# A change to a kernel

A Trainium2 kernel in Tile. Each change is traced through the code before it is run; then its result is given, and at the end why.

## The inputs

From the reference program:

~~~python
D_MODEL = 1024
BATCH = 1
SEQ = 256
DEPTH = 2
HEAD_DIM = 64
ROPE_THETA = 10000.0
Q_BLOCK = 128
LN_EPS = 1e-5
NSA_HEADS = 8
NSA_KV_HEADS = 2
NSA_GROUP = NSA_HEADS // NSA_KV_HEADS
CMP_BLOCK = 32
CMP_STRIDE = 16
CMP_HIDDEN = 2 * HEAD_DIM
SLC_BLOCK = 64
SLC_TOPN = 16
WINDOW = 512
FORCE_BONUS = 1.0e4
MOBA_HEADS = 8
MOBA_BLOCK = 256
MOBA_TOPK = 3
MOBA_Q_BLOCK = 32
SB_HEADS = 16
N_GROUPS = 4
EXPERTS_PER_GROUP = 4
N_EXPERTS = N_GROUPS * EXPERTS_PER_GROUP
TOPK_IN_GROUP = 2
EXPERT_HIDDEN = 256
DEEPNORM_ALPHA = float((2 * DEPTH) ** 0.25)
DEEPNORM_BETA = float((8 * DEPTH) ** -0.25)
N_EVEN = (DEPTH + 1) // 2
N_ODD = DEPTH // 2
NSA_Q_W = NSA_HEADS * HEAD_DIM
NSA_KV_W = NSA_KV_HEADS * HEAD_DIM
NSA_GATE_W = 3 * NSA_HEADS
MOBA_W = MOBA_HEADS * HEAD_DIM
EVEN_WIDTHS = (NSA_Q_W, NSA_KV_W, NSA_KV_W, NSA_KV_W, NSA_KV_W, NSA_KV_W, NSA_KV_W,
               NSA_GATE_W, MOBA_W, MOBA_W, MOBA_W)
EVEN_IN_W = sum(EVEN_WIDTHS)
EVEN_OUT_W = NSA_Q_W + MOBA_W
~~~

The reference program's inputs, by name, type and shape:

~~~text
x: float32 [1, 256, 1024]
positions: int32 [1, 256]
ab_w_in: float32 [1, 1024, 2840]
ab_w_out: float32 [1, 1024, 1024]
nsa_cmp_pos_k: float32 [1, 32, 64]
nsa_cmp_pos_v: float32 [1, 32, 64]
nsa_cmp_w1_k: float32 [1, 2048, 128]
nsa_cmp_w2_k: float32 [1, 128, 64]
nsa_cmp_w1_v: float32 [1, 2048, 128]
nsa_cmp_w2_v: float32 [1, 128, 64]
sb_w_in: float32 [1, 1024, 3072]
sb_w_out: float32 [1, 1024, 1024]
ln_mix_g: float32 [2, 1024]
ln_mix_b: float32 [2, 1024]
ln_ffn_g: float32 [2, 1024]
ln_ffn_b: float32 [2, 1024]
moe_w_grp: float32 [2, 1024, 4]
moe_b_grp: float32 [2, 4]
moe_w_rt: float32 [2, 4, 1024, 4]
moe_b_rt: float32 [2, 4, 4]
moe_w_gate: float32 [2, 16, 1024, 256]
moe_w_up: float32 [2, 16, 1024, 256]
moe_w_down: float32 [2, 16, 256, 1024]
~~~

## The kernel

This version passes the check below. Parts that the changes do not touch are left out, as marked.

~~~python
from contextlib import ExitStack, contextmanager, nullcontext
import numpy as np
import concourse.bass as bass
import concourse.tile as tile
from concourse import mybir
from concourse.bass import ds
from concourse._compat import with_exitstack
F32 = mybir.dt.float32
F32R = mybir.dt.float32r
BF16 = mybir.dt.bfloat16
I32 = mybir.dt.int32
AF = mybir.ActivationFunctionType
OP = mybir.AluOpType
AX = mybir.AxisListType
S, D, NT, NCH = 256, 1024, 2, 8
# ... lines 16 to 28 left out
def trunk(ctx, tc, io):
    nc = tc.nc
    V, A, PE, G, SP = nc.vector, nc.scalar, nc.tensor, nc.gpsimd, nc.sync
# ... lines 32 to 34 left out
    wk = ctx.enter_context(tc.tile_pool(name="wk", bufs=1))
    sm = ctx.enter_context(tc.tile_pool(name="sm", bufs=2))
    pacc = ctx.enter_context(tc.tile_pool(name="pacc", bufs=4, space=PS))
    cur = {}
    last = {}
# ... lines 40 to 45 left out
    def acc():
        return pacc.tile([128, 512], F32, name="acc", tag="acc")
    def pmt():
        return cur["pm"].tile([128, 512], F32, name="pmt", tag="m", bufs=cur["mb"])
    def pst():
        return cur["pm"].tile([128, 512], F32, name="pst", tag="s", bufs=2)
    def xbuf(shape, dt, name):
        return wk.tile(shape, dt, name=name, tag="xbuf")
    def chunks(w):
        return w.rearrange("p (c n) -> p c n", c=NCH)
    def load_block(src, n=512, pieces=1):
        w = wtile("wb")[:, 0:NCH * n].rearrange("p (c n) -> p c n", c=NCH)
        k = NCH // pieces
# ... lines 59 to 67 left out
    wr = cst.tile([128, 2, NCH, 32], F32, name="wr")
    w2 = cst.tile([128, 2, HD], F32, name="w2")
    lnT = cst.tile([128, 2, NCH, 2], F32, name="lnT")
# ... lines 71 to 104 left out
    before = cst.tile([128, 4, 4], BF16, name="before")
    V.tensor_scalar(before, ij, 0.0, None, op0=OP.is_lt)
# ... lines 107 to 135 left out
        for cc in (c1, c2, c3):
            V.scalar_tensor_tensor(ang, kk, -cc, ang, op0=OP.mult, op1=OP.add)
        V.tensor_scalar(ang[:, :, 0:32], ang[:, :, 0:32], float(np.float32(np.pi / 2)), None, op0=OP.add)
        lim = 3.1415925
        V.tensor_scalar(ang, ang, lim, -lim, op0=OP.min, op1=OP.max)
        sc = sm.tile([128, NT, 64], F32, name="sincos", tag="kk", bufs=1)
        A.activation(sc, ang, AF.Sin)
        act_set("natural_log_exp_and_others")
        for r, f in ((0, 1.0), (1, HD ** -0.5)):
            for h in range(2):
                V.tensor_scalar(COS[:, r, :, h * 32:h * 32 + 32], sc[:, :, 0:32], f, None, op0=OP.mult)
                V.tensor_scalar(SIN[:, r, :, h * 32:h * 32 + 32], sc[:, :, 32:64], f if h else -f, None, op0=OP.mult)
    bsw = cst.tile([128, 2, 2, 20], F32, name="bsw")
    def router_consts():
        for l in range(2):
            p = pmt()
            for c in range(NCH):
                PE.matmul(p[0:2, 0:20], lnT[:, l, c], wr[:, l, c, 0:20], start=(c == 0), stop=(c == NCH - 1))
            rows = sm.tile([2, 20], F32, name="rrow")
            V.tensor_copy(rows, p[0:2, 0:20])
            for i in range(2):
                PE.matmul(p[:, 32 + 32 * i:52 + 32 * i], identf[0:2, i:i + 1].to_broadcast([2, 128]), rows, start=True, stop=True)
            V.tensor_tensor(bsw[:, l, 0], p[:, 32:52], bsw[:, l, 0], OP.add)
            V.tensor_copy(bsw[:, l, 1], p[:, 64:84])
            V.tensor_tensor(wr[:, l], wr[:, l], lnT[:, l, :, 1:2].to_broadcast([128, NCH, 32]), OP.mult)
    def split(dst_h, dst_l, src):
        A.activation(dst_h, src, AF.Copy)
        if len(src.shape) == 3 and src.shape[1] == 2:
            for i in range(2):
                V.tensor_tensor(dst_l[:, i], src[:, i], dst_h[:, i].bitcast(F32), OP.subtract)
        elif len(src.shape) == 2 and src.shape[1] > 512:
            for i in range(0, src.shape[1], 512):
                V.tensor_tensor(dst_l[:, i:i + 512], src[:, i:i + 512], dst_h[:, i:i + 512].bitcast(F32), OP.subtract)
        else:
            last["lo"] = V.tensor_tensor(dst_l, src, dst_h.bitcast(F32), OP.subtract).ins
    def split_w(pp, wv, cq, n, fine=False):
        wh = pp.tile([128, 2, 512], F32R, name="wh", tag="wh", bufs=3)
        wl = pp.tile([128, 2, 512], F32R, name="wl", tag="wl", bufs=3)
        if fine:
            for c in range(2):
                split(wh[:, c, 0:n], wl[:, c, 0:n], wv[:, 2 * cq + c])
        else:
            split(wh[:, :, 0:n], wl[:, :, 0:n], wv[:, 2 * cq:2 * cq + 2, :])
        return wh, wl
    def proj_nat(pp, wv, n, xh, xl, fine=False, between=None):
        a = [acc(), acc()]
        for cq in range(4):
            wh, wl = split_w(pp, wv, cq, n, fine and cq == 0)
            for t in range(NT):
                ts = slice(t * 128, t * 128 + 128)
                for c in range(2):
                    cc = 2 * cq + c
                    PE.matmul(a[t][:, :n], xh[:, cc, ts], wh[:, c, :n], start=(cc == 0), stop=False)
                    PE.matmul(a[t][:, :n], xl[:, cc, ts], wh[:, c, :n], start=False, stop=False)
                    PE.matmul(a[t][:, :n], xh[:, cc, ts], wl[:, c, :n], start=False, stop=(cc == NCH - 1))
            if between:
                between(cq)
        return a
    def room_ahead(name):
        return wp.tile([128, 4096], F32R, name=name, tag="w").rearrange("p (c n) -> p c n", c=NCH)
    def split_ahead_hi(w, wh, cqs):
# ... lines 197 to 219 stand in the diff
            wh, wl = split_w(pp, wv, cq, 512)
            for f in range(4):
                o = a[f // 2][:, (f % 2) * 256:(f % 2) * 256 + 256]
                fs = slice(f * 128, f * 128 + 128)
                for c in range(2):
                    cc = 2 * cq + c
                    PE.matmul(o, wh[:, c, fs], xh[:, cc], start=(cc == 0 and f % 2 == 0), stop=False, skip_group_check=True)
                    PE.matmul(o, wh[:, c, fs], xl[:, cc], start=False, stop=False, skip_group_check=True)
                    PE.matmul(o, wl[:, c, fs], xh[:, cc], start=False, stop=(cc == NCH - 1), skip_group_check=True)
            if between:
                between(cq)
        return a
    def proj_T_half(pp, wv, f2, xh, xl, between=None):
        a = acc()
        for k in range(2):
            wh, wl = (pp.tile([128, 2, 512], F32R, name=n, tag=n, bufs=3).rearrange("p a (b n) -> p (a b) n", b=2) for n in ("wh", "wl"))
            w = wv[:, 4 * k:4 * k + 4, f2 * 256:f2 * 256 + 256]
            A.activation(wh, w, AF.Copy)
            for i in range(0, 4, 2):
                V.tensor_tensor(wl[:, i:i + 2], w[:, i:i + 2], wh[:, i:i + 2].bitcast(F32), OP.subtract)
            for f in range(2):
                o = a[:, f * 256:f * 256 + 256]
                fs = slice(f * 128, f * 128 + 128)
                for c in range(4):
                    cc = 4 * k + c
                    PE.matmul(o, wh[:, c, fs], xh[:, cc], start=(cc == 0 and f == 0), stop=False, skip_group_check=True)
                    PE.matmul(o, wh[:, c, fs], xl[:, cc], start=False, stop=False, skip_group_check=True)
                    PE.matmul(o, wl[:, c, fs], xh[:, cc], start=False, stop=(cc == NCH - 1), skip_group_check=True)
            if between:
                between(k)
        return a
    def rope(dst, a, nh, t, isq):
        src = a.rearrange("p (h d) -> p h d", d=HD)
        cb = COS[:, isq, t, :]
        sb = SIN[:, isq, t, :]
        tmp = cur["pp"].tile([128, 8, HD], F32, name="ropetmp", tag="ropetmp", bufs=2)
        V.tensor_tensor(dst, src, cb.unsqueeze(1).to_broadcast([128, nh, HD]), OP.mult)
        V.tensor_tensor(tmp[:, :nh, 0:32], src[:, :, 32:64], sb[:, 0:32].unsqueeze(1).to_broadcast([128, nh, 32]), OP.mult)
        V.tensor_tensor(tmp[:, :nh, 32:64], src[:, :, 0:32], sb[:, 32:64].unsqueeze(1).to_broadcast([128, nh, 32]), OP.mult)
        V.tensor_tensor(dst, dst, tmp[:, :nh], OP.add)
    def transp4(srcs, dst, pool=None, dve=False):
        p = pool() if pool else pmt()
        for i, s_ in enumerate(srcs):
            last["T"] = PE.transpose(p[:, i * 128:i * 128 + 128], s_, identf).ins
        pv = p[:, :len(srcs) * 128].rearrange("p (n q) -> p n q", q=128)
        if isinstance(dst, tuple):
            split(dst[0], dst[1], pv)
        elif dve:
            last["C"] = V.tensor_copy(dst, pv).ins
        else:
            A.activation(dst, pv, AF.Copy)
    def keep_warm(n, src, pool):
        p = pool()
        for _ in range(n):
            PE.matmul(p[:, 0:256], identf, src.to_broadcast([128, 256]), start=True, stop=True)
    def load_ln(i, gb):
        for v, src in ((gb[:, 0], io["lng"]), (gb[:, 1], io["lnb"])):
            SP.dma_start(v, src[i:i + 1].to_broadcast([128, D]))
        return gb
    @contextmanager
    def after_ln():
        with tc.issue_after(last["A"]), tc.issue_after(last["V"]):
            yield
    def ln_sum(r, accs):
# ... lines 284 to 287 left out
        last["m"] = V.tensor_scalar(st[:, 2:3], st[:, 0:1], st[:, 1:2], -1.0 / D, op0=OP.add, op1=OP.mult).ins
        return st
    def ln_rstd(r, accs, st):
        nmu, ve, rs, nt = st[:, 2:3], st[:, 3:4], st[:, 4:5], st[:, 5:6]
        for h in range(2):
            last["S"] = A.activation(accs[h], r[:, h * 512:h * 512 + 512], AF.Square, bias=nmu, accum_out=st[:, 6 + h:7 + h]).ins
# ... lines 294 to 296 left out
        last["A"] = A.activation(rs, rs, AF.Exp, scale=-0.5).ins
        V.tensor_scalar(ve, ve, -0.5, None, op0=OP.mult)
        V.scalar_tensor_tensor(nt, ve, rs, rs, op0=OP.mult, op1=OP.mult)
        last["R"] = V.tensor_scalar(rs, nt, 1.5, rs, op0=OP.add, op1=OP.mult).ins
        return rs
    def ln_tile(t, r, accs, gb, u, done, warm=0, gap=None):
        gt, bt = gb[:, 0], gb[:, 1]
        with tc.issue_after(last["V"] if t else last["lo"]):
            st = ln_sum(r, accs)
        if warm:
            keep_warm(warm, st[:, 2:3], pmt)
        with (tc.issue_after(last["lo"]) if t else nullcontext()):
            last["u"] = V.scalar_tensor_tensor(u, r, st[:, 2:3], gt, op0=OP.add, op1=OP.mult).ins
        rs = ln_rstd(r, accs, st)
        if gap:
            gap()
        for h in range(2):
            hs = slice(h * 512, h * 512 + 512)
            last["V"] = V.scalar_tensor_tensor(r[:, hs], u[:, hs], rs, bt[:, hs], op0=OP.mult, op1=OP.add).ins
            done(h)
    def wo_split(wo, xo, c):
        wh, wl = xo[0][:, c % 4], xo[1][:, c % 4]
        split(wh, wl, wo[c // 4][:, c % 4])
        return wh, wl
    def out_proj(a, oc, w, t, first, last, hs_=range(2)):
        wh, wl = w
        ts = slice(t * 128, t * 128 + 128)
        for h in hs_:
            hs = slice(h * 512, h * 512 + 512)
            PE.matmul(a[t][h], oc[:, 0, ts], wh[:, hs], start=first, stop=False)
            PE.matmul(a[t][h], oc[:, 1, ts], wh[:, hs], start=False, stop=False)
            PE.matmul(a[t][h], oc[:, 0, ts], wl[:, hs], start=False, stop=last)
    def load_wo(src):
        ws = []
        for i in range(2):
            w = wtile("wo").rearrange("p (c n) -> p c n", c=4)
            SP.dma_start(w, src[i])
            ws.append(w)
        return ws
    def mk_xT_half(x, xT, t, g, pool=None, dve=False):
        cs_ = slice(4 * g, 4 * g + 4)
        ts = slice(t * 128, t * 128 + 128)
        if isinstance(xT, tuple):
            dst = xT[0][:, cs_, ts], xT[1][:, cs_, ts]
        elif isinstance(xT, list):
            dst = xT[g][:, :, ts]
        else:
            dst = xT[:, cs_, ts]
# ... lines 345 to 364 left out
    def ln_route(l, x, a, oT, wo, xo, rT, pool):
        ws = [wo_split(wo, xo, 4 + c) for c in range(4)]
        lg = sm.tile([128, NT, 20], F32, name="lg")
# ... lines 368 to 372 left out
        def logits(t):
            p = acc()
            for c in range(NCH):
# ... lines 376 to 383 left out
        def finish(t):
# ... lines 385 to 387 left out
            V.scalar_tensor_tensor(lg[:, t], q, rss[t], bsw[:, l, 0], op0=OP.mult, op1=OP.add)
# ... lines 389 to 401 left out
        with tc.issue_after(last["m"]):
            mk_xT(x, rT, 1, pool, 2)
            last["E"] = last["C"]
# ... lines 405 to 408 left out
        keep_warm(1, lg[:, 1, 0:1], pool)
        xhl = None
        if cur["sparse"]:
            xhl = xbuf([128, 2, NT, D], F32R, "xhl")
            A.activation(xhl[:, 0, 0], x[:, 0], AF.Copy)
            G.tensor_tensor(xhl[:, 1, 0], x[:, 0], xhl[:, 0, 0].bitcast(F32), OP.subtract)
        norm(1)
        return lg, xhl
    def ln_affine(x, gb):
        for t in range(NT):
            for i, op in enumerate((OP.mult, OP.add)):
                for h in range(2):
                    hs = slice(h * 512, h * 512 + 512)
                    V.tensor_tensor(x[:, t, hs], x[:, t, hs], gb[:, i, hs], op)
    def mixer0(x, after_proj):
        with psum_pool("pm0", 1) as pm, sb_pool("mix0") as wk0:
            cur["pm"] = pm
            cur["mb"] = 2
            return mixer0_(wk0, x, after_proj)
    def mixer0_(wk, x, after_proj):
        xr = wtile("xr")[:, 0:NCH * S].rearrange("p (c n) -> p c n", c=NCH)
        wv0 = wtile("wb").rearrange("p (c n) -> p c n", c=NCH)
        for k in (slice(0, 1), slice(1, 2), slice(2, 4), slice(4, 6), slice(6, 8)):
            SP.dma_start(xr[:, k], io["xT"][:, k])
            SP.dma_start(wv0[:, k], io["w0"][0][:, k])
        xhl = xbuf([128, 2, NCH, S], F32R, "xhl")
        xh, xl = xhl[:, 0], xhl[:, 1]
        for k in (slice(0, 1), slice(1, 2), slice(2, 4), slice(4, 6), slice(6, 8)):
            split(xh[:, k], xl[:, k], xr[:, k])
        rk = wk.tile([128, NT, 6, HD], F32, name="rk", tag="rk")
        vcn = wk.tile([128, NT, 128], F32, name="vcn", tag="vcn")
        kv = wk.tile([128, 4, S], F32, name="kv", tag="kmT")
# ... lines 441 to 443 left out
        qaT = wk.tile([128, 4, S], F32, name="qaT", tag="qaT")
        oT = {}
        def put_oT(c, o):
            oT[c] = wk.tile([128, 2, S], F32R, name="oT", tag="oT", bufs=6)
# ... lines 448 to 450 left out
        wv = load_block(io["w0"][1], pieces=2)
# ... lines 452 to 455 left out
        def softmax_T(scp, t, nb, PT, ptb, gate):
# ... lines 457 to 459 left out
            P = wk.tile([128, 2, S], F32, name="Pm", tag="Pm", bufs=3)
# ... lines 461 to 464 left out
            if gate is not None:
# ... lines 466 to 527 left out
        a = proj_nat(pp, wv0, 512, xh, xl, True)
# ... lines 529 to 533 left out
        wvq = load_block(io["w0"][2])
        a = proj_nat(pp, wv1, 280, xh, xl)
# ... lines 536 to 543 left out
        a = proj_nat(pp, wv, 512, xh, xl)
# ... lines 545 to 554 left out
        for kv, (src, off) in enumerate(((rk, None), (vcn, None))):
            Dt = wk.tile([128, 2, S], F32, name="Dt", tag="Dt")
# ... lines 557 to 613 left out
        for c in range(4):
            r = slice(32 * c, 32 * c + 32)
            A.activation(vcr[r, c], p[r, 0:128].rearrange("p (g d) -> p g d", g=2), AF.Copy)
        pcT = wk.tile([128, 2, S], F32, name="pcT", tag="pcT")
        scs = pmt()
        for t in range(NT):
            for p_ in range(4):
                o = (t * 4 + p_) * 32
                PE.matmul(scs[:, o:o + 32], qaT[:, p_, t * 128:t * 128 + 128], kcT.rearrange("p g n -> p (g n)"), start=True, stop=True)
        pc = wk.tile([128, 2, NT, 4, 32], F32, name="pc", tag="Dt")
        V.memset(pc, 0.0)
        s2 = sm.tile([128, 2, NT, 4, NCMP], F32, name="cs2", bufs=1)
        for hf in range(2):
            for t in range(NT):
                V.tensor_tensor(s2[:, hf, t], scs[:, t * 128:t * 128 + 128].rearrange("p (h f n) -> p h f n", f=2, n=16)[:, :, hf, 0:NCMP],
                                cmneg[:, t].unsqueeze(1).to_broadcast([128, 4, NCMP]), OP.add)
        m2 = sm.tile([128, 2, NT, 4], F32, name="cm2", bufs=1)
        V.tensor_reduce(m2, s2, AX.X, OP.max)
        s2f = s2.rearrange("p a t h n -> p (a t h) n")
        m2f = m2.rearrange("p a t h -> p (a t h)")
        V.tensor_tensor(s2f, s2f, m2f.unsqueeze(2).to_broadcast([128, 16, NCMP]), OP.subtract)
        A.activation(s2, s2, AF.Exp)
        for hf in range(2):
            V.tensor_tensor(s2[:, hf], s2[:, hf], cmok.unsqueeze(2).to_broadcast([128, NT, 4, NCMP]), OP.mult)
        V.tensor_reduce(m2, s2, AX.X, OP.add)
        V.tensor_scalar(m2, m2, 1e-30, None, op0=OP.max)
        V.reciprocal(m2, m2)
        for hf in range(2):
            V.tensor_tensor(m2[:, hf], m2[:, hf], g3[:, :, 4 * hf:4 * hf + 4, 0], OP.mult)
        for hf in range(2):
            for t in range(NT):
                V.tensor_tensor(pc[:, hf, t, :, 0:NCMP], s2[:, hf, t], m2[:, hf, t].unsqueeze(2).to_broadcast([128, 4, NCMP]), OP.mult)
        for hf in range(2):
            transp4([pc[:, hf, t].rearrange("p h n -> p (h n)") for t in range(NT)],
                    pcT[:, hf].rearrange("p (t q) -> p t q", t=NT))
        wvk = load_block(io["w0"][3])
        nsa_pair(0)
        nsa_at = {(0,2):[1],(1,0):[2],(1,2):[3]}
        for b, wv in enumerate((wvq, wvk)):
            a = proj_nat(pp, wv, 512, xh, xl, between=lambda i: [nsa_pair(p_) for p_ in nsa_at.get((b, i), ())])
            if b == 0:
                wvv = load_block(io["w0"][4])
                dT = qmT = wk.tile([128, 4, S], F32, name="qmT", tag="qmT")
            else:
                dT = kmT = wk.tile([128, 4, S], F32, name="kmT", tag="kmT")
            for t in range(NT):
                rq = pp.tile([128, 8, HD], F32, name="rq", tag="rq", bufs=2)
                rope(rq, a[t], 8, t, 1 - b)
                transp4([rq[:, 2 * i:2 * i + 2].rearrange("p h d -> p (h d)") for i in range(4)], dT[:, :, t * 128:t * 128 + 128])
        a = proj_nat(pp, wvv, 512, xh, xl)
        vm = wk.tile([128, NT, 512], F32, name="vm", tag="qaT")
        for t in range(NT):
            V.tensor_copy(vm[:, t], a[t])
        pctx.__exit__(None, None, None)
        wo = load_wo(io["wo0"])
        xol = wp.tile([128, 4096], F32R, name="xol", tag="w").rearrange("p (c n) -> p c n", c=4)
        after_proj(0)
        xo = (xbuf([128, 4, D], F32R, "xo"), xol)
        a = [[acc(), acc()] for _ in range(NT)]
        for c in range(4):
            moba_pair(c)
            w = wo_split(wo, xo, c)
            for t in range(NT):
                out_proj(a, oT[c], w, t, c == 0, False)
# ... lines 678 to 688 stand in the diff
            split(oT[c][:, 0], oT[c][:, 1], o)
        def pair(c, qT, kT, vt):
            z2 = pm.tile([128, 2, 512], F32, name="z2", tag="z2")
            for ks, qs, o in ((slice(0, 128), slice(0, 256), 0), (slice(128, 256), slice(128, 256), 256)):
                for hf in range(2):
                    r = slice(64 * hf, 64 * hf + 64)
                    PE.matmul(z2[:, hf, o:o + qs.stop - qs.start], kT[r, c, ks], qT[r, c, qs], start=(o == 0), stop=False, skip_group_check=True)
            for hf in range(2):
                z = z2[:, hf]
                zd = z.rearrange("p (a n) -> p a n", a=2)[:, :, 0:128]
                PE.matmul(zd, identb, msq.unsqueeze(1).to_broadcast([128, 2, 128]), start=False, stop=True, skip_group_check=True)
            zz = z2[:, :, 0:384]
            e = wk.tile([128, 2, 384], F32, name="sbe", tag="sb", bufs=5)
            A.activation(e, zz, AF.Abs)
            A.activation(e, e, AF.Exp, scale=-1.0)
            A.activation(e, e, AF.Ln, bias=1.0)
            sp = e
            V.scalar_tensor_tensor(sp, zz, 0.0, e, op0=OP.max, op1=OP.add)
            sph = wk.tile([128, 2, 384], F32R, name="sph", tag="sb", bufs=5)
            spl = wk.tile([128, 2, 384], F32R, name="spl", tag="sb", bufs=5)
            split(sph, spl, sp)
            for hf in range(2):
                z = z2[:, hf]
                for s_ in (sph, spl):
                    PE.matmul(z[:, 0:384], ntri, s_[:, hf], start=False, stop=False, skip_group_check=True)
                    PE.matmul(z[:, 128:256], none_, s_[:, hf, 256:384], start=False, stop=(s_ is spl), skip_group_check=True)
            w = wk.tile([128, 2, 384], F32, name="sbw", tag="sb", bufs=5)
            A.activation(w, zz, AF.Exp)
            o = z2[:, 0]
            for k in range(2):
                for hf in range(2):
                    h = 2 * c + hf
                    PE.matmul(o[64 * hf:64 * hf + 64, 128 * k:256], vt[:, k, h * 64:h * 64 + 64],
                              w[:, hf, 256 * k:256 + 128 * k], start=(k == 0), stop=(k == 1))
            return o
        pctx = sb_pool("proj1", "right")
        pp = pctx.__enter__()
        def head_tiles():
            return [wk.tile([128, 4, S], F32, name=n, tag=n, bufs=2) for n in ("qT", "kT")] + [wk.tile([128, NT, 512], F32, name="vt", tag="vt", bufs=2)]
        def put_V(vt, a):
            for t in range(NT):
                V.tensor_copy(vt[:, t], a[t])
        def put_T(dT, a, s_, f2):
            V.tensor_scalar(dT[:, 2 * f2:2 * f2 + 2], a.rearrange("p (f n) -> p f n", f=2), s_, None, op0=OP.mult)
        def do_pair(c):
# ... lines 734 to 740 stand in the diff
                a = proj_T(pp, wv, xh, xl)
            for f2 in range(2):
                put_T(dT, a[f2], s_, f2)
        hv1 = head_tiles()
        wv = [load_block(io["w1s"][b]) for b in (5, 1, 3)]
        rest = [6, 7]
        plan = {(0,0):[0],(0,1):[1],(0,3):[2],(2,1):[3]}
        between = lambda c0: lambda i: [do_pair(c) for c in plan.get((c0, i), ())]
        put_V(hv1[2], proj_nat(pp, wv[0], 512, xh, xl, between=between(0)))
        a = proj_T(pp, wv[1], xh, xl, between=between(2))
        for f2 in range(2):
            put_T(hv1[0], a[f2], HD ** -0.5, f2)
        put_T(hv1[1], proj_T_half(pp, wv[2], 0, xh, xl), 1.0, 0)
        put_T(hv1[1], proj_T_half(pp, wv[2], 1, xh, xl, lambda i: do_pair(4 + i)), 1.0, 1)
        pctx.__exit__(None, None, None)
        wo = load_wo(io["wo1"])
        xol = wp.tile([128, 4096], F32R, name="xol", tag="w").rearrange("p (c n) -> p c n", c=4)
        after_proj(0)
        xo = (xbuf([128, 4, D], F32R, "xo"), xol)
        a = [[acc(), acc()] for _ in range(NT)]
        for c in range(4):
            if rest:
                do_pair(rest.pop(0))
            w = wo_split(wo, xo, c)
            for t in range(NT):
                out_proj(a, oT[c], w, t, c == 0, False)
        after_proj(1)
        rT = [wk.tile([128, 4, S], F32, name="rT", tag="qT", bufs=2) for _ in range(2)]
        return ln_route(1, x, a, oT, wo, xo, rT, lambda: pm.tile([128, 2, 512], F32, name="z2", tag="z2")[:, 0])
    def router(lg):
        G8 = NT * 4
        l4 = lg.rearrange("p t (g e) -> p t g e", e=4)
        lgr, le = l4[:, :, 0], l4[:, :, 1:5]
        def s8(name):
            return sm.tile([128, G8], F32, name=name)
        def s84(name):
            return sm.tile([128, G8, 4], F32, name=name, bufs=1)
        def b4(v):
            return v.unsqueeze(2).to_broadcast([128, G8, 4])
        n4 = G8 + NT
        lf = lg.rearrange("p t (g e) -> p (t g) e", e=4)
        li = lf.unsqueeze(3).to_broadcast([128, n4, 4, 4])
        lj = lf.unsqueeze(2).to_broadcast([128, n4, 4, 4])
        def s444(name):
            return sm.tile([128, n4, 4, 4], BF16, name=name, bufs=1)
        def by_t(v):
            return v.rearrange("p (t g) e -> p t g e", t=NT)
        ge, gt = s444("rge"), s444("rgt")
        V.tensor_tensor(ge, lj, li, OP.is_ge)
        V.tensor_tensor(gt, lj, li, OP.is_gt)
        V.tensor_tensor(ge, ge, before.unsqueeze(1).to_broadcast([128, n4, 4, 4]), OP.mult)
        V.tensor_tensor(gt, gt, behind.unsqueeze(1).to_broadcast([128, n4, 4, 4]), OP.mult)
        V.tensor_tensor(ge, ge, gt, OP.add)
        rank = sm.tile([128, NT, 5, 4], F32, name="rank4")
        V.tensor_reduce(rank.rearrange("p t g e -> p (t g) e"), ge, AX.X, OP.add)
        keep_warm(1, rank[:, 0, 0, 0:1], pmt)
        og = sm.tile([128, NT, 4], F32, name="og")
        V.tensor_scalar(og, rank[:, :, 0], 0.5, None, op0=OP.is_lt)
        ogf = og.rearrange("p t g -> p (t g)")
        Am = sm.tile([128, NT, NE], BF16, name="Am")
        last["Am"] = V.scalar_tensor_tensor(Am.rearrange("p t (g e) -> p t g e", e=4), rank[:, :, 1:5], 1.5, by_t(b4(ogf)),
# ... lines 802 to 804 left out
        with tc.issue_after(last["Am"]):
# ... lines 806 to 817 left out
        def weights():
# ... lines 819 to 824 left out
            for t in range(NT):
                ts = slice(4 * t, 4 * t + 4)
                V.scalar_tensor_tensor(w1_[:, ts], r1[:, ts], wg[:, t:t + 1], ogf[:, ts], op0=OP.mult, op1=OP.mult)
# ... lines 828 to 839 left out
    def moe(l, x, lg, xhl, out_tile, before_end=None):
        with psum_pool(f"pmo{l}", 4) as pm, sb_pool(f"moe{l}") as wk:
            cur["pm"] = pm
            cur["mb"] = 4
            moe_(pm, wk, l, x, lg, xhl, out_tile, before_end)
    def moe_(pm, wk, l, x, lg, xhl, out_tile, before_end):
# ... lines 846 to 850 left out
        weights, Am = router(lg)
        load_gu(l, 1)
        wloads[l, 2, 0] = {}
        for i in range(2):
            w = chunks(wtile("wgu"))
            SP.dma_start(w, io["wgu"][l * NE + 4 + i])
            for c in range(NCH):
# ... lines 858 to 862 left out
        xh, xl = xhl[:, 0], xhl[:, 1]
# ... lines 864 to 881 left out
        A.activation(xh[:, 1], x[:, 1], AF.Copy)
        for h, ins in enumerate((last["Am"], onehot(0, R[:, :, 0:4], CAP))):
            hs = slice(h * 512, h * 512 + 512)
            with tc.issue_after(ins):
                V.tensor_tensor(xl[:, 1, hs], x[:, 1, hs], xh[:, 1, hs].bitcast(F32), OP.subtract)
# ... lines 887 to 913 left out
        def rest_of_prep():
            Cw = weights()
            V.tensor_copy(C17[:, :, 0:NS], Cw[:, :, 0:NS])
            put_C(slice(0, NS))
# ... lines 918 to 955 left out
            put_C(slice(NS, NE + 1))
# ... lines 957 to 973 left out
        def load_gu_of(u, j):
            n = len(POS[u])
            k = NCH // n
# ... lines 977 to 981 left out
        def load_gu_one(u, i):
            w = chunks(wtile("wgu"))
            SP.dma_start(w, io["wgu"][l * NE:(l + 1) * NE][ds(expert(POS[u][i]), 1)].rearrange("e p c n -> p (e c) n"))
            for c in range(NCH):
# ... lines 986 to 989 left out
        def gather(u):
            w = 256 + (OCAP if u + 2 == OV else 0)
            g = wk.tile([128, NCH, 256 + OCAP], F32, name="xg", tag="xg")
            for c in range(NCH):
                p = pmt()
                for i, (t, src) in enumerate(((0, xh), (1, xh), (0, xl), (1, xl))):
# ... lines 996 to 1003 left out
        ST = wk.tile([128, NBK, S], F32R, name="ST", tag="ST")
        def mk_ST(q0, q1):
            for q in range(q0, q1, 2):
                p = pm.tile([128, 512], F32R, name="pmr", tag="m")
# ... lines 1008 to 1012 left out
        oacc = [[acc(), acc()] for _ in range(NT)]
        def lanes(u):
            n = len(POS[u])
            return [(k, slice(128 // n * k, 128 // n * (k + 1))) for k in range(n)]
        def gate_up(u, g):
            ws = wloads[l, u, 0]
            pg = pmt()
            for c in range(NCH):
                for k, r in lanes(u):
                    PE.matmul(pg[r, :], g[:, c, BASE[u] + r.start:BASE[u] + r.stop], ws[k, c],
                              start=(c == 0), stop=(c == NCH - 1), tile_position=(0, r.start))
# ... lines 1024 to 1038 left out
        def split_y(y, dst=None):
            yh, yl = dst or [wk.tile([128, 512], F32R, name=n, tag=n, bufs=2) for n in ("yh", "yl")]
            split(yh, yl, y)
            last["y"] = last["lo"]
            return yh, yl
        def down(u, dst=(None, None)):
            ys, hT, wd = [], hs[u], wloads[l, u, 1]
            for h in range(2):
# ... lines 1047 to 1051 left out
                ys.append(split_y(y, dst[h]))
            return ys
        def scatter(u, ys, ts=range(NT)):
            for t in ts:
# ... lines 1056 to 1062 left out
        def over_gate_up(gx):
            pg = pmt()
            for c in range(NCH):
                for k in range(4):
                    r = OCAP * k
                    PE.matmul(pg[r:r + OCAP, 0:128], gx[:, c, 256:256 + OCAP], wloads[l, OV, 0][0, c][:, k * 128:k * 128 + 128],
                              start=(c == 0), stop=(c == NCH - 1), tile_position=(0, r))
# ... lines 1070 to 1094 left out
        def over_scatter(yo, ts=range(NT)):
            for t in ts:
                for h in range(2):
                    r = slice(64 * h, 64 * h + 64)
# ... lines 1099 to 1109 left out
            ys[u] = over_down(hs[u]) if u == OV else down(u)
        def do_scatter(u, ts=range(NT)):
            (over_scatter(ys[u], ts) if u == OV else scatter(u, ys[u], ts))
        xg = gather(0)
        pg = front(0)
        sort()
        load_gu_of(3, 0)
        rest_of_prep()
        hid[0], ins = act_h(0, pg)
        with tc.issue_after(ins):
            ln_affine(x, gbm)
        pg = front(1)
        load_gu_of(3, 1)
        load_gu_one(OV, 0)
        hid[1], _ = act_h(1, pg)
        do_tr(0)
        mk_ST(0, 2)
        do_down(0)
        load_d_at(2, 1, wd_tile())
        load_d_of(3, 0, wd_tile())
        load_gu_of(5, 0)
        xg = gather(2)
        pg = front(2)
        load_gu_of(5, 1)
        load_gu_of(5, 2)
        hid[2], _ = act_h(2, pg)
        do_tr(1)
        mk_ST(2, 4)
        do_scatter(0)
        do_down(1)
        load_d_of(3, 1, wd_tile())
        load_d_of(OV, 0, wd_tile())
        pg = front(3)
        load_gu_of(5, 3)
        load_gu_of(6, 0)
        hid[3], _ = act_h(3, pg)
        do_tr(2)
        do_scatter(1)
        do_down(2)
        load_d_of(5, 0, wd_extra())
        load_d_of(5, 1, wd_tile())
        front(4)
        load_gu_of(6, 1)
        do_tr(3)
        mk_ST(4, NBK)
        do_scatter(2)
        do_down(3)
        load_d_of(5, 2, wd_tile())
        load_d_of(5, 3, wd_tile())
        xg = gather(5)
        pg = front(5)
        for j in range(2, 4):
            load_gu_of(6, j)
        w2 = wtile("wd").rearrange("p (e f n) -> p e f n", e=2, f=2)
        load_d_of(6, 0, w2[:, 0])
        load_d_of(6, 1, w2[:, 1])
        hid[5], _ = act_h(5, pg)
        do_tr(4)
        do_scatter(3)
        do_down(4)
        load_d_of(6, 2, wd_tile())
        do_tr(5)
# ... lines 1172 to 1177 stand in the diff
        do_tr(6)
        act_set("natural_log_exp_and_others")
        do_scatter(5, [0])
        yb = xbuf([128, 2, 2, 512], F32R, "yb")
        ys[6] = down(6, [(yb[:, h, 0], yb[:, h, 1]) for h in range(2)])
        if before_end:
            before_end(0)
        last["lo"] = last["y"]
        scatter_end(5, 6)
        lnu = wk.tile([128, NT, D], F32, name="lnu", tag="xg")
        for t in range(NT):
            out_tile(t, oacc[t], gb, lnu[:, t])
            if before_end:
                before_end(t + 1)
    def moe_dense(l, x, lg, xhl, out_tile, before_end=None):
        with psum_pool(f"pmd{l}", 4) as pm, sb_pool(f"moed{l}") as wk:
            cur["pm"] = pm
            cur["mb"] = 4
            moe_dense_(wk, l, x, lg, out_tile, before_end)
    def moe_dense_(wk, l, x, lg, out_tile, before_end):
        def rows(i):
            return load_ln(i, wk.tile([128, 2, D], F32, name="lngb", tag="lngb", bufs=2))
        ln_affine(x, rows(2 * l))
        gb = rows(2 * l + 1)
        weights, Am = router(lg)
        Cw = weights()
        xT = xbuf([128, NCH, S], F32, "xT")
        for t in range(NT):
            mk_xT(x, xT, t)
        oacc = [[acc(), acc()] for _ in range(NT)]
        for e in range(NE):
            w = chunks(wtile("wgu"))
            SP.dma_start(w, io["wgu"][l * NE + e])
            wd = wtile("wd")[:, 0:2048].rearrange("p (f n) -> p f n", f=2)
            SP.dma_start(wd, io["wd"][l * NE + e].rearrange("p (f n) -> p f n", f=2))
            for t in range(NT):
                pg = pmt()
                for c in range(NCH):
                    PE.matmul(pg, xT[:, c, t * 128:t * 128 + 128], w[:, c, :], start=(c == 0), stop=(c == NCH - 1))
                s_ = wk.tile([128, EH], F32, name="silu", tag="silu", bufs=2)
                A.activation(s_, pg[:, 0:EH], AF.Silu)
                h = wk.tile([128, EH], F32, name="hh", tag="hh", bufs=2)
                V.scalar_tensor_tensor(h, pg[:, EH:2 * EH], Cw[:, t, e:e + 1], s_, op0=OP.mult, op1=OP.mult)
                hT = wk.tile([128, 2, 128], F32, name="hT", tag="hT", bufs=2)
                transp4([h[:, i * 128:i * 128 + 128] for i in range(2)], hT)
                for hh in range(2):
                    for fc in range(2):
# ... lines 1225 to 1230 stand in the diff
            out_tile(t, oacc[t], gb, wk.tile([128, D], F32, name="lnu", tag="xg", bufs=2))
            if before_end:
                before_end(t + 1)
    def program(sparse):
        moe_fn = moe if sparse else moe_dense
        cur["sparse"] = sparse
        x = wk.tile([128, NT, D], F32, name="xn", tag="xn")
        wctx = []
        def open_wx(l, part):
            if not sparse:
                return
            if part:
                load_gu(l, 0, [1])
                return
            c = sb_pool(f"wx{l}", "right")
            cur["wx"] = c.__enter__()
            wctx.append(c)
            load_gu(l, 0, [0])
            load_d(l, 0)
            load_d(l, 1)
        def close_wx():
            if wctx:
                wctx.pop().__exit__(None, None, None)
        lg, xhl = mixer0(x, lambda i: open_wx(0, i))
        box = []
        def mid(t, a, gb, u):
            if not box:
                xhl = xbuf([128, 2, NCH, S], F32R, "xhl")
                box.append((xhl[:, 0], xhl[:, 1]))
            def done(h):
# ... lines 1261 to 1283 stand in the diff
                return
            sts = []
            for k in range(NT):
                with tc.issue_after(last["lo"]):
                    sts.append(ln_sum(x[:, k], box1[k][0]))
            for k in range(NT):
                with tc.issue_after(last["m"]):
                    V.scalar_tensor_tensor(box1[k][1], x[:, k], sts[k][:, 2:3], gb[:, 0], op0=OP.add, op1=OP.mult)
            rs = [ln_rstd(x[:, k], box1[k][0], sts[k]) for k in range(NT)]
            for k in range(NT):
                for h in range(2):
                    hs = slice(h * 512, h * 512 + 512)
                    V.scalar_tensor_tensor(x[:, k, hs], box1[k][1][:, hs], rs[k], gb[:, 1, hs], op0=OP.mult, op1=OP.add)
                    SP.dma_start(io["out"][k * 128:k * 128 + 128, hs], x[:, k, hs])
        box1 = []
        moe_fn(1, x, lg, xhl, fin)
        close_wx()
    program(True)
    fmax = sm.tile([1, 1], F32, name="fmax")
    V.tensor_tensor(fmax, flag[:, 0:1], flag[:, 1:2], OP.max)
    fi = sm.tile([1, 1], I32, name="fi")
    V.tensor_copy(fi, fmax)
    r = nc.values_load(fi[0:1, 0:1], min_val=0, max_val=1)
    with tc.If(r > 0):
        program(False)
def _layout(i):
    c = np.ascontiguousarray
    f = {k: np.asarray(v) for k, v in i.items()}
    o = {}
    x = f["x"][0]
    o["x"] = c(x.reshape(2, 128, D).transpose(1, 0, 2))
    o["xT"] = c(x.T.reshape(8, 128, S).transpose(1, 0, 2))
    o["pos"] = c(f["positions"][0].reshape(2, 128).T)
    half = HD // 2
    inv = (10000.0 ** (-np.arange(half) / half)).astype(np.float32)
    o["invf"] = c(np.broadcast_to(inv, (128, half)))
    w = f["ab_w_in"][0]
    sp = np.cumsum([0, 512, 128, 128, 128, 128, 128, 128, 24, 512, 512, 512])
    qa, kc, vc, ksl, vsl, kw, vw, ga, qm, km, vm = [w[:, sp[j]:sp[j + 1]] for j in range(11)]
    def blk(a):
        return a.reshape(8, 128, a.shape[1]).transpose(1, 0, 2)
    perm = np.concatenate([np.r_[h * 64:h * 64 + 64, (h + 4) * 64:(h + 4) * 64 + 64] for h in range(4)])
    o["w0"] = c(np.stack([blk(np.concatenate([kc, ksl, kw, vc], 1)), blk(qa[:, perm]), blk(qm), blk(km), blk(vm)]))
    o["w0g"] = c(blk(np.concatenate([vsl, vw, ga], 1)))
    wo = f["ab_w_out"][0]
    wo = np.concatenate([wo[:512][perm], wo[512:]], 0)
    o["wo0"] = c(wo.reshape(2, 4, 128, D).transpose(0, 2, 1, 3))
    w1 = [f[k][0].reshape(16, 128, 128).transpose(1, 0, 2) for k in ("nsa_cmp_w1_k", "nsa_cmp_w1_v")]
    o["w1"] = c(np.concatenate(w1, 1))
    o["w2"] = c(np.stack([f["nsa_cmp_w2_k"][0], f["nsa_cmp_w2_v"][0]], 1))
    ps = [f[k][0].reshape(16, 2, 64).transpose(1, 2, 0).reshape(128, 16) for k in ("nsa_cmp_pos_k", "nsa_cmp_pos_v")]
    o["sml"] = c(np.concatenate(ps, 1))
    ws = f["sb_w_in"][0]
    o["w1s"] = c(np.stack([blk(ws[:, j * 512:j * 512 + 512]) for j in range(6)]))
    wo = f["sb_w_out"][0]
    o["wo1"] = c(wo.reshape(2, 4, 128, D).transpose(0, 2, 1, 3))
    o["lng"] = c(np.stack([f["ln_mix_g"][0], f["ln_ffn_g"][0], f["ln_mix_g"][1], f["ln_ffn_g"][1]]))
    o["lnb"] = c(np.stack([f["ln_mix_b"][0], f["ln_ffn_b"][0], f["ln_mix_b"][1], f["ln_ffn_b"][1]]))
    wr = np.concatenate([f["moe_w_grp"], f["moe_w_rt"].transpose(0, 2, 1, 3).reshape(2, D, 16), np.zeros((2, D, 12), np.float32)], 2)
    o["lnT"] = c(np.stack([f["ln_mix_b"], f["ln_mix_g"]], 2).reshape(2, 8, 128, 2).transpose(2, 0, 1, 3))
    o["wr"] = c(wr.reshape(2, 8, 128, 32).transpose(2, 0, 1, 3))
    o["br"] = c(np.concatenate([f["moe_b_grp"], f["moe_b_rt"].reshape(2, 16)], 1))
# ... lines 1346 to 1349 left out
def build(nc, arrays):
# ... lines 1351 to 1354 left out
    io["out"] = nc.dram_tensor("out", (S, D), F32, kind="ExternalOutput").ap()
    with _tile.TileContext(nc) as tc:
        trunk(tc, io)
def kernel(**inputs):
# ... lines 1359 to 1364 left out
    return r.results[0]["out"].reshape(1, S, D)
~~~

## The check

Each version is built for the chip and then run in the instruction-level simulator with its race detector on. The run must end, and the outputs must be finite and agree with the reference within bounds. A version can fail by a data race, a semaphore race, a deadlock, NaN or inf, wrong values, a read of memory that it has not written, or a refusal by the build. The simulator fills memory that was never written with NaN and refuses most reads of bytes that still belong to an earlier tile. Tile gives a tile its slot at its first write; tiles of one tag take their slots in the order in which the code first writes them, while other ready work may be reordered; a deadlock over slots is found when the kernel is built. The race detector takes semaphore waits and drains, with what follows from them, as order. Queue order serves between TensorE's matmuls and transposes, except in the row-tile case below; on another engine it does not order a compute instruction's write after an earlier compute instruction's read, whatever the distance. It also counts as data races, when nothing orders them, two engines on one PSUM bank and 32-partition quadrant, reads included; two matmuls from different row tiles of one tiling mode into one bank and quadrant; and two Pool instructions in which different Q7 cores both read or both write the same 16 partitions, the cores being counted from each operand's start partition. A wait on an engine's compute instruction covers its earlier compute instructions. Most reads of SBUF or PSUM bytes last written under another tensor's name are refused, padding included.

## Change 1, to the kernel above

~~~diff
--- before.py
+++ after.py
@@ -197,23 +197,18 @@
         for cq in cqs:
             k = slice(2 * cq, 2 * cq + 2)
             last["Q"] = A.activation(wh[:, k], w[:, k], AF.Copy).ins
-    def split_ahead_lo(w, wh, wl):
-        for c in range(NCH):
+    def split_ahead_lo(w, wh, wl, cs_):
+        for c in cs_:
             if c < 6:
                 G.tensor_tensor(wl[:, c], w[:, c], wh[:, c].bitcast(F32), OP.subtract)
             else:
                 with tc.issue_after(last["lo"]):
                     V.tensor_tensor(wl[:, c], w[:, c], wh[:, c].bitcast(F32), OP.subtract)
-    def proj_ahead(wh, wl, xh, xl):
-        a = [acc(), acc()]
-        for w_ in range(2):
-            for t in range(NT):
-                ts = slice(t * 128, t * 128 + 128)
-                for xx in ((xh, xl) if w_ == 0 else (xh,)):
-                    for c in range(NCH):
-                        PE.matmul(a[t], xx[:, c, ts], (wl if w_ else wh)[:, c], start=(w_ == 0 and xx is xh and c == 0),
-                                  stop=(w_ == 1 and c == NCH - 1))
-        return a
+    def proj_ahead(a, wh, wl, xh, xl, t, w_, cs_=range(NCH)):
+        ts = slice(t * 128, t * 128 + 128)
+        for xx in ((xh,) if w_ else (xh, xl)):
+            for c in cs_:
+                PE.matmul(a, xx[:, c, ts], (wl if w_ else wh)[:, c], start=(w_ == 0 and xx is xh and c == 0), stop=(w_ == 1 and c == NCH - 1))
     def proj_T(pp, wv, xh, xl, between=None):
         a = [acc(), acc()]
         for cq in range(4):
@@ -678,11 +673,11 @@
         after_proj(1)
         rT = [wk.tile([128, 4, S], F32, name="rT", tag=n) for n in ("qmT", "kmT")]
         return ln_route(0, x, a, oT, wo, xo, rT, pmt)
-    def mixer1(x, xh, xl, w0, after_proj):
+    def mixer1(x, xh, xl, va, after_proj):
         with psum_pool("pm1", 2) as pm, sb_pool("mix1") as wk1:
             cur["pm"] = pm
-            return mixer1_(pm, wk1, x, xh, xl, w0, after_proj)
-    def mixer1_(pm, wk, x, xh, xl, w0, after_proj):
+            return mixer1_(pm, wk1, x, xh, xl, va, after_proj)
+    def mixer1_(pm, wk, x, xh, xl, va, after_proj):
         oT = {}
         def put_oT(c, o):
             oT[c] = wk.tile([128, 2, S], F32R, name="oT", tag="oT", bufs=6)
@@ -734,7 +729,7 @@
             o = pair(c % 4, *(hv1 if c > 3 else hv0))
             put_oT(c, o[:, 0:256])
         hv0 = head_tiles()
-        put_V(hv0[2], proj_ahead(*w0, xh, xl))
+        put_V(hv0[2], va)
         for dT, blk, s_ in ((hv0[0], 0, HD ** -0.5), (hv0[1], 2, 1.0)):
             wv = load_block(io["w1s"][blk])
             with (after_ln() if blk == 0 else nullcontext()):
@@ -1172,6 +1167,8 @@
         do_scatter(4)
         do_down(5)
         load_d_of(6, 3, wd_extra())
+        if before_end:
+            before_end(-1)
         gb = load_ln(2 * l + 1, wk.tile([128, 2, D], F32, name="lngb", tag="Poh"))
         pg = front(6)
         hid[6], _ = act_h(6, pg)
@@ -1225,6 +1222,7 @@
                         PE.matmul(oacc[t][hh], hT[:, fc], wd[:, fc, hh * 512:hh * 512 + 512],
                                   start=(e == 0 and fc == 0), stop=(e == NE - 1 and fc == 1))
         if before_end:
+            before_end(-1)
             before_end(0)
         last["lo"] = last["C"]
         for t in range(NT):
@@ -1261,23 +1259,35 @@
                 with (tc.issue_after(last["Q"]) if wbox and t == 0 else nullcontext()):
                     mk_xT_half(x, box[0], t, h)
             def gap():
-                with tc.issue_after(last["S"] if t else last["A"]):
-                    split_ahead_hi(*wbox, range(2 * t, 2 * t + 2))
-            ln_tile(t, x[:, t], a, gb, u, done, 0 if t else 4, gap)
+                with tc.issue_after(last["A"]):
+                    split_ahead_hi(*wbox[0:2], range(0, 2))
+            with (nullcontext() if t else tc.issue_after(last["Q"])):
+                ln_tile(t, x[:, t], a, gb, u, done, *(() if t else (4, gap)))
         def ahead(i):
-            if i == 0:
+            if i < 0:
                 wbox.append(load_block(io["w1s"][4]))
+            elif i == 0:
                 wbox.append(room_ahead("wbh"))
+                split_ahead_hi(*wbox, range(2, 4))
             elif i == 1:
                 last["V0"] = last["V"]
-            else:
                 wbox.append(room_ahead("wbl"))
                 with tc.issue_after(last["V0"]):
-                    split_ahead_lo(*wbox)
-        wbox = []
+                    split_ahead_lo(*wbox, range(0, 3))
+                va.append(acc())
+                proj_ahead(va[0], *wbox[1:], *box[0], 0, 0)
+                proj_ahead(va[0], *wbox[1:], *box[0], 0, 1, range(0, 3))
+            else:
+                with tc.issue_after(last["V0"]):
+                    split_ahead_lo(*wbox, range(3, NCH))
+                va.append(acc())
+                proj_ahead(va[1], *wbox[1:], *box[0], 1, 0)
+                proj_ahead(va[0], *wbox[1:], *box[0], 0, 1, range(3, NCH))
+                proj_ahead(va[1], *wbox[1:], *box[0], 1, 1)
+        wbox, va = [], []
         moe_fn(0, x, lg, xhl, mid, ahead)
         close_wx()
-        lg, xhl = mixer1(x, *box[0], wbox[1:], lambda i: open_wx(1, i))
+        lg, xhl = mixer1(x, *box[0], va, lambda i: open_wx(1, i))
         def fin(t, a, gb, u):
             box1.append((a, u))
             if t == 0:
~~~

### Trace

1. The diff, hunk by hunk.
 - `split_ahead_lo` gains `cs_`, a subset of the 8 chunks of `wbl`.
 - `proj_ahead` now gets its PSUM tile `a`, one `t`, one `w_` and a chunk range. It no longer calls `acc()`.
 - `mixer1`/`mixer1_` take `va` in place of `w0`, and `put_V(hv0[2], va)` reads it.
 - `moe_` calls `before_end(-1)` ahead of `load_ln`, and `moe_dense_` calls it directly ahead of `before_end(0)`.
 - `mid`: the gap runs for t = 0 only with `range(0, 2)`, and `ln_tile` 0 sits under `issue_after(last["Q"])`.
 - `ahead` has steps -1, 0, 1 and 2. They touch pool tag "w" (`wb`, `wbh`, `wbl`), tag "acc" (two more tiles) and `last["Q"]`.

2. Arguments and names. At step -1 `wbox=[w]`; at 0 it is `[w, wbh]`, so `split_ahead_hi(*wbox, range(2, 4))` binds w, wh, cqs. The gap uses `*wbox[0:2]`, the same two. At 1 it is `[w, wbh, wbl]`, so `split_ahead_lo(*wbox, range(0, 3))` binds w, wh, wl, cs_. `proj_ahead(va[0], *wbox[1:], *box[0], 0, 0)` binds a, wh, wl, xh, xl, t=0, w_=0. `mixer1(x, *box[0], va, lambda ...)` is x, xh, xl, va, after_proj. `wbox, va = [], []` runs before `moe_fn(0, ...)`. The call with `fin` passes no `before_end`, so step -1 is skipped in layer 1. All bind.

3. Coverage of `wbh`. cq 2 and 3 (chunks 4 to 7) are written in `ahead(0)`; cq 0 and 1 (chunks 0 to 3) in the gap of tile 0. With t = 1 no gap runs, and none is needed. Both writes are traced before `ahead(1)`, where the first reader stands. Every chunk is written before it is read, under the name `wbh`.

4. Coverage of `wbl`. `ahead(1)` writes 0, 1, 2 on Pool, reading `wh` chunks 0 to 2. `ahead(2)` writes 3, 4, 5 on Pool and 6, 7 on VectorE. Reads: `proj_ahead(..., 0, 1, range(0, 3))` in step 1 takes chunks 0 to 2 only; `range(3, NCH)` and the full pass for t = 1 follow the second split. Is a `wl` chunk read early? The first call passes `wl` too, but with `w_=0` it selects `wh`. No early read exists. The Pool operands are SBUF tiles, so the rule that GpSimd cannot touch PSUM is kept.

5. Activation operands in step 1. `xh[:, c, 0:128]` and `xl` for all 8 chunks come from `done(0)` and `done(1)` of tile 0, where `mk_xT_half` writes 4 chunks at a time. Both ran in `out_tile(0)`, before `before_end(1)`. For t = 1, columns 128:256 are written in `out_tile(1)` before `before_end(2)`. `box[0]` exists by then.

6. Accumulation flags. va[0]: `start` when w_=0, xx is xh, c=0; then 15 more matmuls with w_=0, three with chunks 0 to 2 of `wl`, later five with chunks 3 to 7, the last with `stop`. That is 24. va[1]: 16 plus 8, also one start and one stop. `xx is xh` holds, because the tuple holds the argument itself. va[0]'s group stays open while `out_tile(1)` transposes and va[1] starts. Could another start clear its bits? The Trainium skill's PSUM page says that a first matmul clears the bits over its own 2 KiB bank and written quadrants only. Each `acc()` tile is [128, 512] F32 = 2048 bytes, a whole bank, and transposes go to `pmt()` tiles. No start falls into va[0]'s bank. The set of products is the old one, in another order per row tile, so values differ only by rounding.

7. PSUM slots. `pacc` has bufs=4 and `oacc` fills all four. va[0] is first written in step 1 and needs an `oacc` slot. Which are done? `oacc[0][0]` and `[0][1]` are last touched in `ln_tile` 0: `ln_sum` reads `accs[h]`, and the `AF.Square` writes into it. Both are traced before step 1, and nothing of theirs waits for va. va[1] in step 2 finds the other. `oacc[1]` lives through `out_tile(1)`, which needs no va. In `mixer1_`, `put_V(hv0[2], va)` precedes `proj_T`'s two `acc()` tiles, which take `oacc[1]`'s slots. No cycle. The pool outlives `moe`'s own PSUM pool, because `pacc` is entered on `ctx`; va is therefore valid across `close_wx()`.

8. Bank conflicts. The first matmul into va[0] follows ScalarE's Square writes to the same bank; Tile's release of the old tile depends on all accessors, so a wait stands there. `put_V` reads after the stopped groups, tracked as read after write. Matmuls use K = 128 and M = 128, one row tile, so no cross-row-tile writes arise.

9. Slots of tag "w". The order of first writes is `wb`, `wbh`, `wbl`, as before; `wb` moves ahead of `load_ln` and `front(6)`. The printed lines between steps -1 and 0 call no `wtile`; the body of `front` and the `bufs` count are left out. Could SP block? The `wb` DMA may wait for a weight tile read by fronts or downs; `load_ln` may queue behind it. `gb` is used first in `out_tile`, while expert work needs only loads issued earlier. Nothing that frees an expert weight tile waits for `gb`. `wbh` waits at most for earlier expert weights, and `wbl` likewise, with `wb` and `wbh` held: the same three concurrent tiles as before.

10. Ordering edges. `issue_after` binds only the named instruction's own engine. `ln_tile` 0's ScalarE work follows the cq 3 copy; the gap copies follow `last["A"]`; `done`'s ScalarE work follows the new `last["Q"]`, which the gap sets. This is a chain in code order: Q(0), ln, A, Q(gap), splits. In `ahead(2)` the VectorE chunks follow `last["V0"]` and `last["lo"]`, both earlier. Does the Q(0) copy wait for anything in `ln_tile`? It needs `wb` loaded and a slot freed by earlier weight readers. No loop.

11. Blocked PE queue. The three `wl` matmuls of step 1 may stand in front of tile 1's transposes. They wait for Pool, which needs only `w`, `wbh` and the `wbl` slot; none of these needs tile 1. `xbuf` allocation is untouched, and `yb`'s last readers are in `scatter_end`, earlier.

12. The dense path calls -1, 0, then 1 and 2 in the same order; `last["Q"]` is set at 0 before `mid`, and `oacc[0]` is freed by `ln_tile` 0 in the same way.

13. Weighing. The riskiest new access is the va[0] matmul into a reused `acc` slot during the tail of the layer. It is closed by `ln_tile` 0 being the last user of `oacc[0]`, and by `put_V(hv0[2], va)` coming before any new `acc()`. The residual doubt is the hidden "w" count. The forecast is a pass.

Verdict before the run: it passes the check (chance of passing: 87 in 100).

### Result

The version passed the check. It also gave the right result on a Trainium2 chip.

## Why change 1 passed

A near version read memory that it had not written, or went out of bounds:

~~~text
RuntimeError: Attempt to read data for sbuf tensor wbh_2714 (id: 405) accessed memory that's potentially conflicting with
  - wgu_2293 (line 45, id: 364)
~~~

From that version to this one:

~~~diff
--- before.py
+++ after.py
@@ -1168,4 +1168,6 @@
         do_down(5)
         load_d_of(6, 3, wd_extra())
+        if before_end:
+            before_end(-1)
         gb = load_ln(2 * l + 1, wk.tile([128, 2, D], F32, name="lngb", tag="Poh"))
         pg = front(6)
@@ -1221,4 +1223,5 @@
                                   start=(e == 0 and fc == 0), stop=(e == NE - 1 and fc == 1))
         if before_end:
+            before_end(-1)
             before_end(0)
         last["lo"] = last["C"]
@@ -1257,11 +1260,14 @@
                     mk_xT_half(x, box[0], t, h)
             def gap():
-                with tc.issue_after(last["S"] if t else last["A"]):
-                    split_ahead_hi(*wbox[0:2], range(2 * t, 2 * t + 2))
-            ln_tile(t, x[:, t], a, gb, u, done, 0 if t else 4, gap)
+                with tc.issue_after(last["A"]):
+                    split_ahead_hi(*wbox[0:2], range(0, 2))
+            with (nullcontext() if t else tc.issue_after(last["Q"])):
+                ln_tile(t, x[:, t], a, gb, u, done, *(() if t else (4, gap)))
         def ahead(i):
-            if i == 0:
+            if i < 0:
                 wbox.append(load_block(io["w1s"][4]))
+            elif i == 0:
                 wbox.append(room_ahead("wbh"))
+                split_ahead_hi(*wbox, range(2, 4))
             elif i == 1:
                 last["V0"] = last["V"]
~~~

The place most likely to break is `proj_ahead(va[0], *wbox[1:], *box[0], 0, 0)` in `ahead(1)`. It multiplies all eight chunks of `wbh` before `out_tile(1)` has been traced. The tile comes from tag "w", whose slots earlier expert weights held. Two writers cover it in time: `split_ahead_hi(*wbox, range(2, 4))` in `ahead(0)` writes chunks 4 to 7, and the gap of tile 0 with `range(0, 2)` writes chunks 0 to 3.

The near version had no such copy in `ahead(0)`. Its gap used `range(2 * t, 2 * t + 2)`, so chunks 4 to 7 were written only inside `out_tile(1)`, after the matmuls of `ahead(1)` in code order. Its message names `wbh` read over bytes of `wgu`, which fits that half. The reading instruction is not named; it is likely a matmul of that first call, since `split_ahead_lo` there reads chunks 0 to 2 only.

The kernel before change 1 split by `2 * t` too, but ran `proj_ahead` in `mixer1_`, after both gaps. The deciding rule comes from the check as stated and the message: most reads of bytes last written under another tensor's name are refused, and this one was. The order of calls comes from the code.

The trace in hindsight. Step 3 held the deciding point, counting who writes each half of `wbh` before `ahead(1)`, and step 4 did the same for `wbl`. Step 13 nevertheless named the reused `acc` slot as the riskiest access, while the near version failed at `wbh`.

Step 6 is false where it says the products come "in another order per row tile": for each row tile both versions run `xh` and then `xl` against `wh`, chunks 0 to 7, then `xh` against `wl`, chunks 0 to 7, so the order is unchanged.

Steps 9 and 11 lean on left-out lines, such as the `bufs` of tag "w" and the bodies of `front` and `scatter_end`. The pass settles for the build that the slots suffice without deadlock.

To carry over. When a consumer of a tile filled in parts is moved to an earlier stage, list which stage writes each part and check that every chunk the moved call reads is written before it in code order.
